# A change to a kernel

A Trainium2 kernel in Tile. Each change is traced through the code before it is run; then its result is given, and at the end why.

## The inputs

From the reference program:

~~~python
D_MODEL = 2048
BATCH = 1
SEQ = 256
DEPTH = 2
N_A_LAYERS = DEPTH // 2
N_B_LAYERS = DEPTH - N_A_LAYERS
EPS = 1e-6
GLA_HEADS = 4
GLA_KEY_DIM = D_MODEL // 2
GLA_VAL_DIM = D_MODEL
GLA_HEAD_K = GLA_KEY_DIM // GLA_HEADS
GLA_HEAD_V = GLA_VAL_DIM // GLA_HEADS
GLA_GATE_RANK = 16
GLA_GATE_NORMALIZER = 16.0
GLA_CHUNK = 64
MOBA_HEADS = 16
MOBA_HEAD_DIM = D_MODEL // MOBA_HEADS
MOBA_BLOCK = 256
MOBA_TOPK = 3
MOBA_Q_CHUNK = 32
REL_BUCKETS = 32
REL_MAX_DISTANCE = 128
FFN_HIDDEN = ((8 * D_MODEL // 3 + 255) // 256) * 256
CONV_WIDTH = 3
kernel_name = "yoco_gla_moba_convffn_t5bias"
_drawn_inputs = setup_inputs
def setup_inputs(seed: int = 0) -> dict:
    key = jax.random.key(seed)
    ks = jax.random.split(key, 21)
    f32 = jnp.float32
    def nrm(k, shape, scale):
        return jax.random.normal(k, shape, f32) * scale
    def gain(k, shape):
        return 1.0 + 0.02 * jax.random.normal(k, shape, f32)
    D, KD, VD, R = D_MODEL, GLA_KEY_DIM, GLA_VAL_DIM, GLA_GATE_RANK
    HD = MOBA_HEADS * MOBA_HEAD_DIM
    F = FFN_HIDDEN
    return {
        "x": nrm(ks[0], (BATCH, SEQ, D), 1.0),
        "gla_norm": gain(ks[1], (N_A_LAYERS, D)),
        "gla_w_in": nrm(ks[2], (N_A_LAYERS, D, 2 * KD + 2 * VD), D ** -0.5),
        "gla_gk_w1": nrm(ks[3], (N_A_LAYERS, D, R), D ** -0.5),
        "gla_gk_w2": nrm(ks[4], (N_A_LAYERS, R, KD), R ** -0.5),
        "gla_gk_b": nrm(ks[5], (N_A_LAYERS, KD), 0.1),
        "gla_o_norm": gain(ks[6], (N_A_LAYERS, GLA_HEAD_V)),
        "gla_w_out": nrm(ks[7], (N_A_LAYERS, VD, D), VD ** -0.5),
        "kv_norm": gain(ks[8], (D,)),
        "kv_w": nrm(ks[9], (D, 2 * HD), D ** -0.5),
        "k_norm_w": gain(ks[10], (MOBA_HEAD_DIM,)),
        "moba_norm": gain(ks[11], (N_B_LAYERS, D)),
        "moba_w_q": nrm(ks[12], (N_B_LAYERS, D, HD), D ** -0.5),
        "moba_q_norm": gain(ks[13], (N_B_LAYERS, MOBA_HEAD_DIM)),
        "moba_w_out": nrm(ks[14], (N_B_LAYERS, HD, D), HD ** -0.5),
        "rel_bias": nrm(ks[15], (REL_BUCKETS, MOBA_HEADS), 0.2),
        "ffn_norm": gain(ks[16], (DEPTH, D)),
        "ffn_w_up": nrm(ks[17], (DEPTH, D, 2 * F), D ** -0.5),
        "ffn_conv_w": nrm(ks[18], (DEPTH, CONV_WIDTH, 2 * F), CONV_WIDTH ** -0.5),
        "ffn_conv_b": nrm(ks[19], (DEPTH, 2 * F), 0.02),
        "ffn_w_down": nrm(ks[20], (DEPTH, F, D), F ** -0.5),
    }
def setup_inputs(seed=0):
    import zlib
    import numpy as np
    out = dict(_drawn_inputs(seed))
    spreads = {}
    factors = {'gla_o_norm': 4.389,
     'kv_norm': 8.0,
     'k_norm_w': 8.0,
     'moba_norm': 8.0,
     'moba_q_norm': 8.0,
     'ffn_norm': 3.051,
     'ffn_conv_b': 3.02,
     'rel_bias': 3.101}
    for name, (base, spread) in spreads.items():
        noise = np.random.default_rng([zlib.crc32(name.encode()), seed]).standard_normal(out[name].shape)
        drawn = base * np.exp(spread * noise) if base else spread * noise
        out[name] = __import__('jax').numpy.asarray(drawn.astype(out[name].dtype))
    for name, factor in factors.items():
        out[name] = (out[name] * factor).astype(out[name].dtype)
    return out
~~~

## The kernel

This version passes the check below. Parts that the changes do not touch are left out, as marked.

~~~python
import math
from contextlib import ExitStack, nullcontext
import concourse.bass as bass
import concourse.tile as tile
from concourse import mybir
from concourse._compat import with_exitstack
F32 = mybir.dt.float32
F32R = mybir.dt.float32r
I32 = mybir.dt.int32
AF = mybir.ActivationFunctionType
OP = mybir.AluOpType
AX = mybir.AxisListType
PSUM = bass.MemoryType.PSUM
DRAM = bass.MemoryType.DRAM
D = 2048
S = 256
KT = D // 128
NP = KT // 2
KD = 1024
VD = 2048
GH = 4
HV = VD // GH
MH = 16
F = 5632
FT = F // 128
EPS = 1e-6
NEG = -3.0e38
C_GN, C_KVN, C_MN, C_FN, C_ON, C_KN, C_QN, C_CW = 0, 16, 32, 48, 80, 84, 85, 86
C_CB = C_CW + 2 * 3 * 2 * FT
NC_COLS = C_CB + 2 * 2 * FT
def _order(text):
    words = text.replace("|", " ").split()
    return [(int(k.rstrip("+")), k.endswith("+")) for k in words], len(text.split("|")[1].split())
EARLY = (1, 3, 5, 7, 9, 11, 13)
ORDERS = {
    "go": [_order("0 1+ 2 3+ 4 | 5 6 7"), _order("0 2 1+ 3+ 4 | 5 6 7")],
    "dn0": [_order("0 2 4 6 8 1+ 10 3+ 12 5+ 14 7+ 16 9+ 17 11+ 13+ 18 15+ | 19 20 21"),
            _order("0 2 4 1+ 6 3+ 8 5+ 10 7+ 12 9+ 14 11+ 13+ 16 15+ 18 17+ 19 | 20 21")],
    "mo": [_order("0 2 1+ 3+ 4 | 5 6 7"), _order("0 2 1+ 3+ 4 | 5 6 7")],
    "dn1": [_order("0 2 4 6 8 1+ 10 3+ 12 5+ 14 7+ 16 9+ 17 11+ 13+ 18 15+ | 19 20 21"),
            _order("0 1+ 2 3+ 4 5+ 6 7+ 8 9+ 10 11+ 12 13+ 14 15+ 16 17+ 18+ | 19 20 21")],
    "kv": [_order("0 1 2 3+ 4 5+ | 6 7")],
    "k": [_order("0 1+ 2 3+ 4+ | 5 6 7")],
    "mq": [_order("0 1 2+ 3 4+ | 5 6 7")],
    "up": [_order("0 1 2 3+ 4 5+ | 6 7")] * 5,
    "g": [_order("0 2 5 1+ 3+ 4+ | 6 7")],
}
DIRECT = ("kv", "k", "mq", "g", "up")
BLOCKS = (0, 4, 8, 12, 16)
GROUPS = [j for j in range(FT // 2) if j not in BLOCKS and j - 1 not in BLOCKS]
TURNS = ((0, (1, 2)), (0, (1, 2)), (1, (0, 1)), (1, (0, 1)), (1, (1, 2)), (1, (1, 2)))
class WeightStream:
    AHEAD = 2
    def __init__(self, tc, raw, parts):
        self.tc, self.nc, self.raw, self.parts = tc, tc.nc, raw, parts
        self.chunks, self.halves = [], []
        self.tiles, self.split = {}, {}
        self.n_dma = self.n_split = 0
        self.cuts, self.lead, self.deep, self.free = {}, {}, set(), set()
        self.sums, self.slot, self.first = {}, None, []
        self.latest, self.low = [], None
    def add(self, w, g, cols):
        for c0 in range(0, cols, 2048):
            n = min(2048, cols - c0)
            for o in range(0, n, 1024):
                self.halves.append((len(self.chunks), o, "plain"))
            self.chunks.append((w, g, c0, n))
    def add_quads(self, w, g, order, deep, free):
        first = len(self.halves)
        for i, (_, seven) in enumerate(order[0]):
            c = len(self.chunks)
            self.halves += ([(c, 0, "b11"), (c, 1024, "wide"), (c, 0, "t13"), (c, 0, "t24")] if seven else
                            [(c, 0, "wide"), (c, 1024, "wide")])
            self.chunks.append((w, g, 2048 * i, 2048))
        if deep:
            self.deep.update(range(first, len(self.halves)))
        if free:
            self.free.update(range(first, len(self.halves)))
    def _dma(self, upto):
        while self.n_dma < min(upto, len(self.chunks)):
            w, g, c0, n = self.chunks[self.n_dma]
            t = self.raw.tile([128, 2048], F32, name="wraw")
            for a, b in self.cuts.get(self.n_dma, ((0, n),)):
                rows = w[g, 128 * c0:128 * (c0 + n)].rearrange("(p c) -> p c", p=128)
                self.nc.sync.dma_start(t[:, a:b], rows[:, a:b])
                for job in self.lead.get((self.n_dma, a), ()):
                    job()
            self.tiles[self.n_dma] = t
            self.n_dma += 1
    def _sums(self, c):
        V, src = self.nc.vector, self.tiles[c]
        t13, t24 = (self.slot([128, 1024], F32, k) for k in ("t13", "t24"))
        V.tensor_sub(t13, src[:, 512:1536], src[:, 0:1024])
        V.tensor_add(t24[:, :512], t13[:, 512:], src[:, :512])
        V.tensor_sub(t24[:, 512:], src[:, 1536:], t24[:, :512])
        self.sums[c] = {"t13": t13, "t24": t24}
    def behind(self):
        stack = ExitStack()
        for ins in self.latest:
            stack.enter_context(self.tc.issue_after(ins))
        return stack
    def in_order(self, n, engine):
        return self.tc.issue_after(self.latest[engine]) if n not in self.free and self.latest else nullcontext()
    def prefetch(self, i):
        nc = self.nc
        while self.n_split < len(self.halves):
            n = self.n_split
            c, o, kind = self.halves[n]
            if n > i + self.AHEAD + (kind != "plain") + 2 * (n in self.deep):
                break
            self._dma(c + 1)
            for c_, _, kind_ in self.halves[n:n + (5 if n in self.deep else 3)]:
                if kind_ == "b11" and c_ not in self.sums:
                    self._dma(c_ + 1)
                    self._sums(c_)
            src = self.sums[c][kind] if kind in ("t13", "t24") else self.tiles[c][:, o:o + 1024]
            if kind == "b11":
                src = src[:, :512]
            if kind != "plain" and n % 4 == 3 or n in self.deep and n % 2:
                hi, lo = self.slot([128, 1024], F32R, "whi"), self.slot([128, 1024], F32R, "wlo")
            else:
                hi = self.parts.tile([128, 1024], F32R, name="whi")
                lo = self.parts.tile([128, 1024], F32R, name="wlo")
            for a, b in ((0, 512), (512, 1024)) if n < 2 else ((0, src.shape[1]),):
                with self.tc.issue_after(self.first[min(n, 1)]) if n + a else nullcontext():
                    with self.in_order(n, 0):
                        one = nc.scalar.copy(hi[:, a:b], src[:, a:b])
                with self.in_order(n, 1) if n + a else self.tc.issue_after(self.low):
                    two = nc.vector.tensor_sub(lo[:, a:b], src[:, a:b], hi[:, a:b].bitcast(F32))
                self.latest = [one.ins, two.ins]
            self.split[n] = (hi, lo)
            self.n_split += 1
            if kind == "t24":
                del self.sums[c]
            if kind == "wide" and o == 1024 or kind == "plain" and (
                    self.n_split == len(self.halves) or self.halves[self.n_split][0] != c):
                del self.tiles[c]
                self._dma(c + 4)
    def get(self, i):
        self.prefetch(i)
        return self.split.pop(i)
@with_exitstack
def trunk(ctx: ExitStack, tc: tile.TileContext, xT, x0g, x_tok, cst, msk, w1p, w2a, w_k, w_qa, w_v2, w_v, w_gs, w_g, w_go,
          w_up0s, w_up0, w_dn0, w_kk, w_kv, w_kvs, w_mq, w_mqs, w_mo,
          w_up1s, w_up1, w_dn1, rel, onehot, out):
    nc = tc.nc
    V, A, T = nc.vector, nc.scalar, nc.tensor
    keep = ctx.enter_context(tc.tile_pool(name="keep", bufs=1))
    big = ctx.enter_context(tc.tile_pool(name="big", bufs=38))
    raw = ctx.enter_context(tc.tile_pool(name="raw", bufs=3))
    parts = ctx.enter_context(tc.tile_pool(name="parts", bufs=3))
    tmp = ctx.enter_context(tc.tile_pool(name="tmp", bufs=7))
    small = ctx.enter_context(tc.tile_pool(name="small", bufs=2))
    banks = ctx.enter_context(tc.tile_pool(name="banks", bufs=8, space=PSUM))
    dram = ctx.enter_context(tc.tile_pool(name="dram", bufs=1, space=DRAM))
    def slot(shape, dt, name):
        return big.tile(shape, dt, name=name, tag="slot")
    def temp(name, shape=(128, 2, S), dt=F32):
        return tmp.tile(list(shape), dt, name=name, tag="temp")
    def bank(name, shape):
        return banks.tile(list(shape), F32, name=name, tag="bank")
    def accs():
        return [bank(f"acc{t}", (128, 512)) for t in range(2)]
    ws = WeightStream(tc, raw, parts)
    plan = [(w_v2, 1, 16384), (w_v, 2, 8192), (w_k, "k", None), (w_qa, 2, 8192), (w_gs, "g", None), (w_g, 2, 8192), (w_go, "go", None),
            (w_up0s, w_up0, "up"), (w_dn0, "dn0", None),
            (w_mq, (0,), 8192), (w_mqs, "mq", None), (w_mq, (1,), 8192), (w_kk, 4, 8192), (w_kv, 2, 8192), (w_kvs, "kv", None), (w_mo, "mo", None),
            (w_up1s, w_up1, "up"), (w_dn1, "dn1", None)]
    for w, groups, cols in plan:
        if cols == "up":
            for J in range(FT // 2):
                if J in BLOCKS:
                    ws.add_quads(w, BLOCKS.index(J), ORDERS["up"][BLOCKS.index(J)], False, False)
                elif J in GROUPS:
                    ws.add(groups, GROUPS.index(J), 8192)
            continue
        if cols is None:
            for g, order in enumerate(ORDERS[groups]):
                ws.add_quads(w, g, order, groups in ("go", "mo"), groups == "mo")
            continue
        for g in range(groups) if isinstance(groups, int) else groups:
            ws.add(w, g, cols)
    ws.slot = slot
    hs = [slot([128, 2, 2, S], F32, f"h{p}") for p in range(NP // 2)]
    h = [hs[p // 2][:, p % 2] for p in range(NP)]
    cs = keep.tile([128, NC_COLS], F32, name="cs")
    mk = keep.tile([128, 256], F32, name="mk")
    ones = keep.tile([128, 128], F32R, name="ones")
    kqw = keep.tile([128, 1], F32, name="kqw")
    mhalf = keep.tile([128, 8], F32, name="mhalf")
    V.memset(ones.bitcast(F32), 1.0)
    idle = slot([128, 512], F32R, "idle")
    nc.gpsimd.memset(idle.bitcast(F32), 0.0)
    junk = bank("junk", (128, 512))
    for _ in range(9):
        T.matmul(junk, ones, idle, start=True, stop=True)
    V.memset(mhalf, -0.5)
    h0 = slot([128, 2, S + KT], F32, "h0")
    h[0] = h0[:, :, :S]
    gn = h0[:, 0, S:]
    def load_x(p, i=slice(0, 2), queue=nc.sync):
        return queue.dma_start(h[p][:, i], xT[p].rearrange("a (b c) -> a b c", b=2)[:, i])
    begun = A.dma_start(h0[:, 0], x0g)
    with tc.issue_after(begun.ins):
        begun = load_x(0, 1, A)
    with tc.issue_after(begun.ins):
        A.preload_act_table_set("natural_log_exp_and_others")
    ws.cuts = {0: ((0, 512), (512, 1024), (1024, 2048)), 1: ((0, 1024), (1024, 2048))}
    ws.lead[2, 0] = [lambda: nc.sync.dma_start(cs[:, :C_CW], cst[:, :C_CW])]
    for p, at in ((1, (0, 1024)), (2, (1, 1024)), (3, (2, 0)), (4, (3, 0)), (5, (4, 0)), (6, (5, 0)), (7, (6, 0))):
        ws.lead.setdefault(at, []).append(lambda p=p: load_x(p))
    w1f = slot([128, KT, 16], F32, "w1f")
    w2s = slot([17, KD], F32, "w2s")
    def load_rest():
        nc.sync.dma_start(w1f.rearrange("a b c -> a (b c)"), w1p)
        nc.sync.dma_start(w2s, w2a)
        nc.sync.dma_start(cs[:, C_CW:], cst[:, C_CW:])
        nc.sync.dma_start(mk, msk)
    def load_rows(c):
        xt.append(slot([128, 2, 512], F32, "xt"))
        nc.sync.dma_start(xt[c], x_tok[:, :, 512 * c:512 * c + 512].rearrange("t p f -> p t f"))
    xt = []
    for c in range(4):
        ws.lead.setdefault((5 + c, 0), []).append(lambda c=c: load_rows(c))
    ws.lead[9, 0] = [load_rest]
    ws._dma(3)
    ident = mk[:, 0:128]
    tri = mk[:, 128:256].bitcast(I32)
    def col(c):
        return gn[:, c - C_GN:c - C_GN + 1] if C_GN <= c < C_GN + KT else cs[:, c:c + 1]
    def make_xw(p, c, name, src):
        x = slot([128, 2, 2 * S], F32R, name)
        for i in range(2):
            n = col(c + 2 * p + i)
            if not ws.first:
                hi = V.tensor_scalar(x[:, i, :S], src[:, i, :], n, None, op0=OP.mult)
            else:
                hi = A.activation(x[:, i, :S], src[:, i, :], AF.Copy, scale=n)
            ws.first.append(hi.ins)
            lo = V.scalar_tensor_tensor(x[:, i, S:], src[:, i, :], n, x[:, i, :S].bitcast(F32),
                                        op0=OP.mult, op1=OP.subtract)
            ws.low = ws.low or lo.ins
        return x
    def spread_sum(ps, sq):
        halves_ = temp("sum_parts", dt=F32R)
        split(halves_[:, 0], halves_[:, 1], sq)
        for i in range(2):
            T.matmul(ps, ones, halves_[:, i], start=i == 0, stop=i == 1)
    cur = [0]
    later = []
    def after(steps, job):
        later.append((cur[0] + steps, job))
    def step():
        due = [job for at, job in later if at <= cur[0]]
        later[:] = [(at, job) for at, job in later if at > cur[0]]
        for job in due:
            job()
        halves_ = ws.get(cur[0])
        cur[0] += 1
        return halves_
# ... lines 261 to 277 left out
    def behind(job):
        with ws.behind():
            job()
# ... lines 281 to 287 left out
        def rounded():
            c = slot([128, 4, 2, 128], F32R, "comb")
            split(c[:, :, 0], c[:, :, 1], t)
            into[k] = c
# ... lines 292 to 295 left out
    def combine_parts(k, xs, into, wait=0):
        t = temp("whole")
        V.tensor_add(t, xs[k][:, :, :S], xs[k][:, :, S:])
        combine(k, [(t[:, i, :128], t[:, i, 128:]) for i in range(2)], into, wait)
    def combine_late(k, xs, into, far=False):
        behind(lambda: combine_parts(k, xs, into, 5 if far else 2))
    def combine_far(k, xs, into):
        combine_late(k, xs, into, True)
    def sevens(name):
        return {k for order, _ in ORDERS[name] for k, seven in order if seven}
    def down(name, xs, combos, res, done, jobs, only=None):
        for b, (order, n_tail) in enumerate(ORDERS[name]):
# ... lines 308 to 312 left out
            for k in new:
                at = next(i for i, (k_, _) in enumerate(order) if k_ == k)
                back, make = {"dn": (4, combine_far), "up": (2, combine_late), "kv": (3, combine_late)}.get(
                    name[:2], (2, combine_parts))
                todo.setdefault(max(at - back, 0), []).append(lambda k=k, make=make: make(k, xs, combos))
# ... lines 318 to 323 left out
            def prods(*todo, apart=()):
                w = step()
                for n, _, _ in todo:
                    if n not in p:
                        p[n] = bank(f"p{n}", (128, 512))
                turns = [(xi, wi, job) for xi, wi in ((0, 0), (1, 0), (0, 1)) for job in todo]
                if apart:
                    turns.sort(key=lambda turn: apart.index(turn[2][0]))
                for xi, wi, (n, x, f) in turns:
                    left[n] -= 1
                    T.matmul(p[n], x[xi], w[wi][:, 512 * f:512 * f + 512], start=n not in begun, stop=left[n] == 0)
                    begun.add(n)
            def part(k, i, t):
                x = xs[k][:, i, 128 * t:]
                return x[:, :128], x[:, S:S + 128]
            def comb(k, f):
                return combos[k][:, f, 0], combos[k][:, f, 1]
# ... lines 341 to 400 left out
    def rows(xs):
        return lambda kt: xs[kt // 2][:, kt % 2, :]
    def split(dst_hi, dst_lo, src):
        A.copy(dst_hi, src)
        V.tensor_sub(dst_lo, src, dst_hi.bitcast(F32))
    class Norm:
        def __init__(self, c, name, woven=False):
            self.c, self.name, self.is_woven, self.xs = c, name, woven, []
            self.ss = small.tile([128, 2, 4], F32, name="ss_n")
        def operand(self, p, src):
            self.xs.append(make_xw(p, self.c, self.name, src))
        def square(self, t, c, src):
            A.activation(temp("junk", (128, 512)), src, AF.Square, accum_out=self.ss[:, t, c:c + 1])
        def close(self):
            m = small.tile([128, 2], F32, name="m_n")
            self.col = small.tile([128, 2], F32, name="col_n")
            V.tensor_reduce(m, self.ss, axis=AX.X, op=OP.add)
            V.tensor_scalar(m, m, 1.0 / D, EPS, op0=OP.mult, op1=OP.add)
            nc.gpsimd.tensor_tensor(self.col, m, mhalf[:, :2], op=OP.pow)
        def weave(self):
            self.woven = small.tile([128, 2], F32, name="woven_n")
            for t in range(2):
                for i in range(4):
                    q = 2 * (i % 2) + t
                    A.copy(self.woven[32 * i:32 * i + 32, t:t + 1], self.col[32 * q:32 * q + 32, i // 2:i // 2 + 1])
        def spread(self, to):
            d = temp("diag", (128, 2, 128))
            for t in range(2):
                V.tensor_scalar(d[:, t], ident, self.col[:, t:t + 1], None, op0=OP.mult)
            ps = bank("row", (128, S))
            spread_sum(ps, d.rearrange("p a b -> p (a b)"))
            A.copy(to, ps[:to.shape[0]])
# ... lines 433 to 447 left out
    def split_rows(v, src, scale):
        A.activation(v[:, 0, :], src, AF.Copy, scale=scale)
        V.scalar_tensor_tensor(v[:, 1, :], src, scale, v[:, 0, :].bitcast(F32), op0=OP.mult, op1=OP.subtract)
    def v_out(v, ps, n):
        r0, r1 = (n.col[:, t:t + 1] for t in range(2))
        split_rows(v[0], ps[0], r0)
        A.activation(v[1], ps[1], AF.Copy, scale=r1)
    def mix(out_, v, n, ph, pl, p1):
        vh, vl = v[0][:, 0, n:n + 128], v[0][:, 1, n:n + 128]
        T.matmul(out_, vh, ph, start=True, stop=False)
        T.matmul(out_, vh, pl, start=False, stop=False)
        T.matmul(out_, vl, ph, start=False, stop=False)
        T.matmul(out_[:, 128:], v[1][:, n:n + 128], p1, start=False, stop=True)
    def turned(name, groups, a=4, t=2):
        scratch_ = dram.tile([groups, 4, 32, 4, a * t * 32], F32, name=name)
        def fresh():
            return slot([128, 4, a, t, 32], F32, "z")
        def square(z, src, t):
            V.transpose(z[:, :, :, t].rearrange("p q a c -> p a q c"), src.rearrange("p (a q c) -> p a q c", q=4, c=32))
        def store(g, z):
            nc.gpsimd.dma_start(scratch_[g].rearrange("i r q x -> (i r) (q x)"),
                                z.rearrange("p q a t c -> p (q a t c)"))
        def load(g):
            f = slot([128, 4, a * t * 32], F32, "turned")
            for q in range(4):
                nc.gpsimd.dma_start(f[32 * q:32 * q + 32], scratch_[g][:, :, q].rearrange("i r x -> r i x"))
            return f.rearrange("p i (a t c) -> p a t i c", a=a, t=t)
        def through(g, z, jobs, fetch=2):
            got = {}
            after(1, lambda: store(g, z))
            after(fetch, lambda: got.update(f=load(g)))
            def run(job):
                with ws.behind():
                    job(got["f"])
            for lag, job in jobs:
                after(lag, lambda job=job: run(job))
# ... lines 484 to 509 left out
    def gate_logits(hd):
        gp = bank("gk", (128, 2, S))
        for i in range(2):
            T.matmul(gp[:, i, :], w2t[:, (2 * hd + i) * 128:(2 * hd + i + 1) * 128], zst,
                     start=True, stop=True)
        gp = gp.rearrange("p a b -> p (a b)")
        A.activation(la[hd // 2][:, hd % 2], gp, AF.Abs)
        A.activation(ng[hd // 2][:, hd % 2], gp, AF.Relu, scale=-1.0 / 16.0)
    def gate_decay():
        for i in range(2):
            A.activation(la[i], la[i], AF.Exp, scale=-1.0)
        for i in range(2):
            A.activation(la[i], la[i], AF.Ln, bias=1.0)
            V.scalar_tensor_tensor(la[i], la[i], -1.0 / 16.0, ng[i], op0=OP.mult, op1=OP.subtract)
        for hd in range(GH):
            V.tensor_tensor_scan(bt[hd // 2][:, hd % 2], smask, la[hd // 2][:, hd % 2], 0.0, OP.mult, OP.add)
    def gate_split():
        for i in range(2):
            split(w1s[i][:, :, :16], w1s[i][:, :, 32:48], w1f[:, 8 * i:8 * i + 8, :])
        A.copy(w2t[0:17], w2s)
        A.copy(w2t[64:81], w2s)
        V.tensor_sub(w2t[32:49], w2s, w2t[0:17].bitcast(F32))
    def v_gla(hd, ps):
        for t in range(2):
            split_rows(vg[hd][t], ps[t], nrm.col[:, t:t + 1])
# ... lines 535 to 543 left out
        after(0, lambda hd=hd, ps=ps: v_gla(hd, ps))
    def chunks(t):
        return t.rearrange("p a (c j) -> p a c j", j=64)
    def tiles(t):
        return t.rearrange("p a (c j) -> p a c j", j=128)
    kie, qq, dec = [], [], []
    def blocks(t):
        return t.rearrange("p (t i c) -> p t i c", t=2, i=4)
    def ordered(name, f, scale):
        w = temp(name)
        for i in range(2):
            A.activation(blocks(w[:, i]), f[:, i], AF.Copy, scale=scale[i] if isinstance(scale, list) else scale)
        return w
    def chunks(t):
        return t.rearrange("p a (c j) -> p a c j", j=64)
    def tiles(t):
        return t.rearrange("p a (c j) -> p a c j", j=128)
    kie, qq, dec = [], [], []
    def keys(hd, f):
        k = ordered("k", f, 1.0)
        b = bcum[hd]
        d = small.tile([128, 2, 4], F32, name="dec", bufs=4)
# ... lines 566 to 582 left out
    def queries(hd, f):
        q = ordered("q", f, 1.0)
        eb = temp("eb")
        A.activation(eb, bcum[hd], AF.Exp)
        qk = qq[hd]
        V.tensor_mul(qk[:, :, :S], q, eb)
        A.copy(qk[:, :, 256:320], qk[:, :, 128:192])
        V.tensor_mul(qk[:, :, 320:384], qk[:, :, 192:256], dec[hd][:, :, 2:3].to_broadcast([128, 2, 64]))
    def evacuated(ps, scale):
        z = fresh()
        for t in range(2):
            tok = temp("tok", (128, 512))
            A.activation(tok, ps[t], AF.Copy, scale=scale[:, t:t + 1])
            square(z, tok, t)
        return z
    fresh, square, through = turned("keys", 2)
    zs = {}
    def key_rows(t, g, x):
        if t == 0:
            zs[g] = fresh()
        A.activation(x, x, AF.Copy, scale=nrm.col[:, t:t + 1])
        square(zs[g], x, t)
        if t:
            through(g, zs[g], [(8 + i, lambda f, hd=2 * g + i, i=i: keys(hd, f[:, 2 * i:2 * i + 2]))
                               for i in range(2)])
# ... lines 608 to 621 left out
        at = att[:, hd % 2, :]
# ... lines 623 to 628 left out
    def gla_values(hd):
        p, v = heads[hd].pop("p"), vg[hd]
        o = slot([128, 2, 512], F32, "o")
        ss = small.tile([128, 2], F32, name="ss_o", bufs=4)
# ... lines 633 to 639 left out
        r = small.tile([128, 2], F32, name="r_o", bufs=4)
# ... lines 641 to 643 left out
    col16 = small.tile([128, 2], F32, name="col16", bufs=1)
# ... lines 645 to 656 left out
    def gated(c, f):
        g = ordered("g", f[:, 2 * (c % 2):], [col(C_ON + 2 * (c % 2) + i) for i in range(2)])
        gx = slot([128, 2, 2 * S], F32R, "go")
        split(gx[:, :, :S], gx[:, :, S:], g)
        if c in sevens("go"):
            combine(c, [(g[:, i, :128], g[:, i, 128:]) for i in range(2)], go_sums)
        go.append(gx)
    def gate(hd, ps):
        z = fresh()
        for t in range(2):
            g = temp("tok", (128, 512))
            A.activation(g, ps[t], AF.Silu, scale=nrm.col[:, t:t + 1])
            V.scalar_tensor_tensor(g, heads[hd]["o"][:, t, :], heads[hd]["r"][:, t:t + 1], g,
                                   op0=OP.mult, op1=OP.mult)
            square(z, g, t)
        return z
    fresh, square, through = turned("gates", GH)
    zg = {}
    def gate_rows(t, hd, g):
        if t == 0:
            zg[hd] = fresh()
        A.activation(g, g, AF.Silu, scale=nrm.col[:, t:t + 1])
        V.scalar_tensor_tensor(g, heads[hd]["o"][:, t, :], heads[hd]["r"][:, t:t + 1], g, op0=OP.mult, op1=OP.mult)
        square(zg[hd], g, t)
        if t:
            through(hd, zg[hd], [(8 + hd + 2 * i, lambda f, c=2 * hd + i: gated(c, f)) for i in range(2)])
# ... lines 683 to 686 left out
    def lag_of(J):
        if J + 1 in BLOCKS:
            order, n_tail = ORDERS["up"][BLOCKS.index(J + 1)]
            pairs = sum(seven for _, seven in order)
            return 2 * len(order) + 2 * pairs if pairs > 1 else 2 * (len(order) - n_tail) + 2 * pairs + 2
        if J - 1 in BLOCKS:
            return 13
        return 9 if J < FT // 2 - 2 else 7
    def ffn(layer, nrm, then):
# ... lines 696 to 699 left out
        turned = dram.tile([FT // 2, 16, 32, 4, 64], F32, name=f"turned{layer}")
        def square(ps):
            z = slot([128, 16, 2, 32], F32, "z")
            for t in range(2):
                tok = temp("tok", (128, 512))
                A.activation(tok, ps[t], AF.Copy, scale=nrm.woven[:, t:t + 1])
                V.transpose(z[:, :, t, :], tok.rearrange("p (a b) -> p a b", b=32))
            return z
        def store(J, z):
            nc.gpsimd.dma_start(turned[J].rearrange("(a i) r q c -> (i r) a (q c)", a=4),
                              z.rearrange("p (a q) t c -> p a (q t c)", a=4))
        def load(J):
            f = slot([128, 4, S], F32, "upT")
            for q in range(4):
                nc.gpsimd.dma_start(f[32 * q:32 * q + 32].rearrange("p a (i c) -> p (a i) c", i=4),
                                  turned[J][:, :, q, :].rearrange("a r c -> r a c"))
            return f
        def taps(j, t, au):
            for i in range(2):
                n = i * FT + j
                A.activation(au[i][:, j % 2, :], t[:, i, :], AF.Identity, bias=col(cb + n),
                             scale=col(cw + 2 * 2 * FT + n))
            for i in range(2):
                n = i * FT + j
                u = au[i][:, j % 2]
                V.scalar_tensor_tensor(u[:, 1:], t[:, i, :S - 1], col(cw + 2 * FT + n), u[:, 1:],
                                       op0=OP.mult, op1=OP.add)
                V.scalar_tensor_tensor(u[:, 2:], t[:, i, :S - 2], col(cw + n), u[:, 2:],
                                       op0=OP.mult, op1=OP.add)
        def product(au):
            A.activation(au[0], au[0], AF.Silu)
            V.tensor_mul(au[0], au[0], au[1])
        def hidden(J, au):
            hid.append(slot([128, 2, 2 * S], F32R, "hid"))
            split(hid[-1][:, :, :S], hid[-1][:, :, S:], au[0])
            if J in EARLY:
                combine(J, [(au[0][:, i, :128], au[0][:, i, 128:]) for i in range(2)], sums, 1)
        def convolve(J, t):
            au = temp("gate"), temp("value")
            behind(lambda: taps(2 * J, t[:, 0:2, :], au))
            after(2, lambda: behind(lambda: taps(2 * J + 1, t[:, 2:4, :], au)))
            after(3, lambda: behind(lambda: product(au)))
            after(4, lambda: behind(lambda: hidden(J, au)))
        f, first = {}, {}
        def onto(J, z):
            lag = lag_of(J)
            after(1, lambda: store(J, z))
            after(max(lag - 7, 2), lambda: f.update({J: load(J)}))
            after(lag, lambda: convolve(J, f[J]))
        def up_rows(t, J, x):
            if t == 0:
                first[J] = slot([128, 16, 2, 32], F32, "z")
            A.activation(x, x, AF.Copy, scale=nrm.woven[:, t:t + 1])
            V.transpose(first[J][:, :, t, :], x.rearrange("p (a b) -> p a b", b=32))
            if t:
                onto(J, first[J])
        x_sums = {}
        for J in range(FT // 2):
            if J in BLOCKS:
                b = BLOCKS.index(J)
                down("up", nrm.xs, x_sums, None, lambda t, c, x: up_rows(t, J + c - 2 * b, x), {}, b)
            elif J in GROUPS:
                onto(J, gemm_tok(xs, 1, square))
        then(hid, sums)
    def scratch(name):
        t = dram.tile([2, 128, D], F32, name=name)
        return lambda a, c: t[a, :, 512 * c:512 * c + 512]
    def onward(nrm, keep_row, parked=None):
        sums = {}
        def done(t, c, x):
            sums[t, c] = x
            nc.gpsimd.dma_start(keep_row(t, c), x)
            nrm.square(t, c, x)
# ... lines 773 to 787 left out
    def middle(name, xs, combos, res, nrm, keep_row, at, feature_major, parked=None):
        done, back = onward(nrm, keep_row, parked)
        jobs = {}
        for q, (b, i) in enumerate(at):
            jobs.setdefault(b, {}).setdefault(i, []).append(lambda q=q: back(q))
        down(name, xs, combos, res, done, jobs)
        for q in range(len(at), NP):
            after(1 if feature_major else q - 3, lambda q=q: back(q))
        after(2 if feature_major else 3, nrm.close)
        if feature_major:
            after(3, nrm.weave)
    rows1, rows2, rows3 = scratch("rows1"), scratch("rows2"), scratch("rows3")
    hspill = dram.tile([NP, 128, 2 * S], F32, name="hspill")
    def from_input(t, c):
        return x_tok[t, :, 512 * c:512 * c + 512]
    def last_down(hid, sums):
        def done(t, c, x):
            (A if t and c % 2 else nc.sync).dma_start(out[t, :, 512 * c:512 * c + 512], x)
        down("dn1", hid, sums, rows3, done, {})
# ... lines 807 to 813 left out
    bscr = dram.tile([MH, 384], F32, name="bscr")
    def bias_inputs():
        oh = slot([32, 384], F32, "oh")
        rl = small.tile([32, MH], F32, name="rl", bufs=1)
        nc.gpsimd.dma_start(oh, onehot)
        nc.gpsimd.dma_start(rl, rel)
        bias_from.extend((oh, rl))
    def bias_rows():
        oh, rl = bias_from
        bp = bank("biasrow", (MH, 384))
        T.matmul(bp, rl, oh, start=True, stop=True)
        brow = temp("brow", (MH, 384))
        A.copy(brow, bp)
        V.memset(brow[:, 0:127], NEG)
        nc.gpsimd.dma_start(bscr, brow)
    def bias_load(g):
        t = slot([128, 4, S], F32, "bias")
        s = bscr[:]
        nc.gpsimd.dma_start(t, bass.AP(tensor=s.tensor, offset=s.offset + 4 * g * 384,
                                       ap=[[1, 128], [384, 4], [1, S]]))
        bias.append(t)
    head_z, head_square, head_through = turned("heads", 8)
    def head_rows(t_, sq, t, src):
        r = n_q.col[:, t:t + 1]
        A.activation(sq[:, t, :], src, AF.Square, scale=r)
        A.activation(t_[:, t, :], src, AF.Copy, scale=r)
    def head_norm(ps, name):
        t_, sq = slot([128, 2, 512], F32, name), slot([128, 2, 512], F32, "hsq")
        for t in range(2):
            head_rows(t_, sq, t, ps[t])
        return head_scaled(t_, sq)
    def head_scaled(t_, sq):
        ss = small.tile([128, 8], F32, name="ss")
        V.tensor_reduce(ss, sq.rearrange("p t (h d) -> p (t h) d", d=128), axis=AX.X, op=OP.add)
        V.tensor_scalar(ss, ss, 1.0 / 128, EPS, op0=OP.mult, op1=OP.add)
        rr = small.tile([128, 8], F32, name="rr")
        nc.gpsimd.tensor_tensor(rr, ss, mhalf, op=OP.pow)
        u = t_.rearrange("p t (h d) -> p (t h) d", d=128)
        V.tensor_mul(u, u, rr[:, :, None].to_broadcast([128, 8, 128]))
        z = head_z()
        for t in range(2):
            head_square(z, t_[:, t], t)
        return z
    def features(x, f, scale, t0):
        A.activation(f[0].rearrange("p a (i c) -> p a i c", i=4), x[:, :, 0], AF.Copy, scale=scale)
        for c in range(2):
            w = temp("feat", (128, 2, S - 128 * t0))
            for i in range(2):
                A.activation(w[:, i].rearrange("p (t i c) -> p t i c", i=4, c=32), x[:, 2 * c + i, t0:], AF.Copy,
                             scale=scale)
            split(f[1][c][:, :, 0, :], f[1][c][:, :, 1, :], w)
# ... lines 865 to 867 left out
    def softmax(hd):
# ... lines 869 to 875 left out
        st = small.tile([128, 4], F32, name="st")
# ... lines 877 to 895 left out
    def spread_weights(hd, f):
        if hd % 8 == 0:
            p1s.append(slot([128, 8, 128], F32, "p1"))
        if hd % 2 == 0:
            p0s.append(slot([128, 2, 2, S], F32R, "p0"))
        hi, lo = (p0s[-1][:, hd % 2, i].rearrange("p (a i c) -> p a i c", a=2, i=4) for i in range(2))
        split(hi, lo, f[:, :2])
        A.copy(p1s[-1][:, hd % 8].rearrange("p (i c) -> p i c", i=4), f[:, 2])
# ... lines 904 to 914 left out
            def sums():
                with ws.behind():
                    combine(p, [(w[:, i, :128], w[:, i, 128:]) for i in range(2)], ox_sums)
# ... lines 918 to 926 left out
    def fetch(m):
        hf.append(slot([128, 2, 2, S], F32, "hf"))
        for q in (0, 1):
            nc.gpsimd.dma_start(hf[m][:, q], hspill[2 * m + q].rearrange("a (b c) -> a b c", b=2))
# ... lines 931 to 936 left out
    def q_features(g, z):
        if g % 2 == 0:
            q8.append(slot([128, 8, 128], F32, "q0"))
        q1 = slot([128, 4, 2, 128], F32R, "q1")
        f = (q8[-1][:, g % 2 * 4:g % 2 * 4 + 4], (q1[:, 0:2], q1[:, 2:4]))
        qf.append(f)
        head_through(g, z, [(11, lambda x: features(x, f, 1.0, 1))])
    def q_rows(t, c, x):
        if t == 0:
            rows_of[c] = slot([128, 2, 512], F32, "q"), slot([128, 2, 512], F32, "hsq")
        head_rows(*rows_of[c], t, x)
        if t:
            q_features(1 + c, head_scaled(*rows_of[c]))
# ... lines 950 to 963 left out
    def v_tiles():
        if len(vm) % 2 == 0:
            vm1.append(slot([128, 2, 512], F32, "vm1"))
        vm.append((slot([128, 2, 512], F32R, "vm0"), vm1[-1][:, len(vm) % 2, :]))
    def v_uses():
        for c in range(2):
            after(3 + c, lambda v=vm[-1], p=2 * len(vm) - 2 + c: values(v, p))
    def v_rows(t, c, x):
        if t == 0:
            v_tiles()
            split_rows(vm[-1][0], x, n_q.col[:, 0:1])
        else:
            A.activation(vm[-1][1], x, AF.Copy, scale=n_q.col[:, 1:2])
            v_uses()
# ... lines 978 to 985 left out
def _chunks(w):
    import numpy as np
    g, _, n = w.shape
    full = n // 2048 * 2048
    body = w[:, :, :full].reshape(g, 128, full // 2048, 2048).transpose(0, 2, 1, 3).reshape(g, -1)
    return np.ascontiguousarray(np.concatenate([body, w[:, :, full:].reshape(g, -1)], axis=1))
def _groups(w, width):
    k, n = w.shape
    return _chunks(w.reshape(k // 128, 128, n // width, width).transpose(2, 1, 0, 3)
                   .reshape(n // width, 128, -1))
def _both_groups(w):
    k, _ = w.shape
    return _chunks(w.reshape(k // 256, 2, 128, 2, 512).transpose(2, 0, 3, 1, 4).reshape(1, 128, -1))
def _quads(w, orders):
    import numpy as np
    k, n = w.shape
    q = w.reshape(k // 256, 2, 128, n // 1024, 2, 512).transpose(3, 2, 0, 1, 4, 5)
    q = np.stack([q[..., 0, 0, :], q[..., 0, 1, :], q[..., 1, 1, :], q[..., 1, 0, :]], axis=3)
    rows_ = []
    for g, (order, n_tail) in enumerate(orders):
        body, tail = (q[g][:, [k for k, _ in part]] for part in (order[:-n_tail], order[-n_tail:]))
        tail = tail[:, :, [0, 3, 1, 2]].reshape(128, n_tail, 2, 2, 512).transpose(0, 2, 1, 3, 4)
        rows_.append(np.concatenate([body.reshape(128, -1), tail.reshape(128, -1)], axis=1))
    return _chunks(np.stack(rows_))
def _pairs(w):
    k, n = w.shape
    return w.reshape(k, 2, n // 256, 128).transpose(0, 2, 1, 3).reshape(k, n)
def _columns(w, starts, width):
    import numpy as np
    w = _pairs(w)
    return np.concatenate([w[:, 512 * j:512 * j + width] for j in starts], axis=1)
def _buckets():
    import numpy as np
    d = np.arange(256)
    big = 16 + (np.log(np.maximum(d, 1).astype(np.float32) / np.float32(16))
                / np.float32(math.log(8.0)) * np.float32(16)).astype(np.int32)
    b = np.where(d < 16, d, np.minimum(big, 31))
    oh = np.zeros((32, 384), np.float32)
    oh[b, 127 + d] = 1.0
    return oh
def kernel(**inputs):
# ... lines 1027 to 1030 left out
    def cols(v):
        return np.ascontiguousarray(v.reshape(-1, 128).T)
    def slab(t):
        return np.ascontiguousarray(t.reshape(NP, 2, 128, S).transpose(0, 2, 1, 3)).reshape(NP, 128, 2 * S)
# ... lines 1035 to 1043 left out
    arrays = {
# ... lines 1045 to 1057 left out
        "w_go": _quads(a["gla_w_out"][0], ORDERS["go"]),
        "w_up0s": _quads(_columns(a["ffn_w_up"][0], BLOCKS, 1024), ORDERS["up"]),
        "w_up0": _groups(_columns(a["ffn_w_up"][0], GROUPS, 512), 512),
        "w_dn0": _quads(a["ffn_w_down"][0], ORDERS["dn0"]),
# ... lines 1062 to 1066 left out
        "w_mo": _quads(a["moba_w_out"][0], ORDERS["mo"]),
        "w_up1s": _quads(_columns(a["ffn_w_up"][1], BLOCKS, 1024), ORDERS["up"]),
        "w_up1": _groups(_columns(a["ffn_w_up"][1], GROUPS, 512), 512),
        "w_dn1": _quads(a["ffn_w_down"][1], ORDERS["dn1"]),
# ... lines 1071 to 1074 left out
    args = [nc.dram_tensor(n, v.shape, mybir.dt.from_np(v.dtype), kind="ExternalInput").ap()
            for n, v in arrays.items()]
    args.append(nc.dram_tensor("out_0_dram", (2, 128, D), F32, kind="ExternalOutput").ap())
# ... lines 1078 to 1083 left out
~~~

## The check

Each version is built for the chip and then run in the instruction-level simulator with its race detector on. The run must end, and the outputs must be finite and agree with the reference within bounds. A version can fail by a data race, a semaphore race, a deadlock, NaN or inf, wrong values, a read of memory that it has not written, or a refusal by the build. The simulator fills memory that was never written with NaN and refuses most reads of bytes that still belong to an earlier tile. Tile gives a tile its slot at its first write; tiles of one tag take their slots in the order in which the code first writes them, while other ready work may be reordered; a deadlock over slots is found when the kernel is built.

## Change 1, to the kernel above

~~~diff
--- before.py
+++ after.py
@@ -42,11 +42,11 @@
     "kv": [_order("0 1 2 3+ 4 5+ | 6 7")],
     "k": [_order("0 1+ 2 3+ 4+ | 5 6 7")],
     "mq": [_order("0 1 2+ 3 4+ | 5 6 7")],
-    "up": [_order("0 1 2 3+ 4 5+ | 6 7")] * 5,
+    "up": [_order("0 1 2 3+ 4 5+ | 6 7")] * 5 + [_order("0 1 2 4 3+ 6 5+ | 7")],
     "g": [_order("0 2 5 1+ 3+ 4+ | 6 7")],
 }
 DIRECT = ("kv", "k", "mq", "g", "up")
-BLOCKS = (0, 4, 8, 12, 16)
+BLOCKS = (0, 4, 8, 12, 16, 19)
 GROUPS = [j for j in range(FT // 2) if j not in BLOCKS and j - 1 not in BLOCKS]
 TURNS = ((0, (1, 2)), (0, (1, 2)), (1, (0, 1)), (1, (0, 1)), (1, (1, 2)), (1, (1, 2)))
 class WeightStream:
~~~

### Trace

1. Hunk one, `"up"`: a sixth order is appended, `"0 1 2 4 3+ 6 5+ | 7"` with one tail quad. It sets the layout of `w_up0s`/`w_up1s` and the kinds of weight halves. Hunk two, `BLOCKS`: 19 is added. J=19 and J=20 leave `GROUPS` (12 entries become 10), and `lag_of` and the loop in `ffn` change for J=18..20. Tag "slot" (38 buffers) and `x_sums` are touched.

2. Do host layout and stream agree? `_columns(..., BLOCKS, 1024)` takes columns 9728..10751 of 11264 for J=19, which is in range. `_quads` pairs six groups with six orders. `add_quads` gives six plain quads times 2 halves plus two `+` quads times 4, so 20 halves over 8 chunks. `GROUPS` is 2,3,6,7,10,11,14,15,18,21 on both sides. Indices agree.

3. Does `hid` still append in J order? Let c=0 be the end of group 18. `lag_of(18)`: 19 is in BLOCKS and pairs=2, giving 2*8+2*2=20, so convolve at 20. J=19 finishes near c=19 with lag 9, so 28. J=20 finishes near 20 with lag 13, so 33. J=21 finishes near 28 with lag 7, so 35. Each `hidden` follows 4 later, so the order holds. Loads come at `max(lag - 7, 2)`, after the stores at 1.

4. Does the new order need new sums? Its sevens are 3 and 5, those of the other blocks, so `x_sums` holds the same two tiles. They must now live until block 19. The body of `down` is partly left out; its `for k in new` and `combos` are printed.

5. How many slots are live inside block 19? Every tile counted is 4 KiB under tag "slot". `nrm.xs`: 8, all needed by J=21. `x_sums`: 2. `sums` for EARLY 1,3,5,7,9,11,13: 7, needed by the down projection. That makes 17.

6. Which `hid` tiles exist? Block 16 ends at c=-8. J=15 convolves there and appends at c=-4. J=16 finishes near c=-10, convolves near -1 and appends near 3. J=17 finishes at -8, loads `upT` at -2, runs taps at 5 and 7, and appends at 9. So for c=4..7 there are 17 `hid` (0..16) plus `upT` of 17. Total 17+17+1=35.

7. What does the stream add? Block halves are 0..7 plain quads, 8..11 the `3+` quad, 12..13, 14..17 the `5+` quad, 18..19. `prefetch` looks at `halves[n:n + 3]`, so `_sums` for quad 3 runs at n=6, near c=3, and takes `t13` and `t24`: 37. `t13` stays until half 10 is split, `t24` until half 11.

8. Then `n % 4 == 3` takes `whi` and `wlo` from `self.slot`. Halves before `w_up0s`: 16+16+22+16+22+16+40=148, a multiple of 4. In layer 0 the cases are relative halves 3,7,11,15,19. Half 7 is split at c=4 (AHEAD 2 plus 1): 37+2=39 against 38. If `hid` of 16 slips one step, this would just fit at 38.

9. Layer 1 checks the margin. dn0 adds 60+62=122 halves and the streams between add multiples of 4, so its base is 2 mod 4 and the cases are relative 1,5,9,13,17. Half 9 is split at c=6, with `t13`/`t24` live, 17 `hid` live, and `upT` of 17 waiting for its second taps at c=7. Again 39, with more room in timing.

10. Can the excess wait harmlessly? The only tile of these soon freed is `upT` of 17. Its taps run as `behind(lambda: taps(...))`, and `behind` enters `issue_after` for `ws.latest`, the newest split. The taps on ScalarE and VectorE are thus queued behind the `wlo` subtraction, which waits for the slot that those taps would free. `t24` is released only by half 11, still later. That closes a cycle.

11. Does the same count refute the old code? In old block 16 at c=8, where half 11 is split, `hid` is 15 (0..14) and no `upT` is live: 17+15+2+2=36. It fits, and the old tail had plain groups without `t13`/`t24`.

12. Other places: PSUM use per block is that of the earlier blocks, and `taps` and `up_rows` are index-driven. A tail of one quad passes through unseen lines of `down`, so nothing is claimed there.

13. Forecast: slot demand in block 19 should exceed 38 by one while the releasing taps are ordered behind the waiting split, so a slot deadlock at build is expected. The uncertainty is the exact step at which unseen `down` lines hand over rows, and the margin is one slot.

Verdict before the run: it deadlocks (chance of passing: 30 in 100).

### Result

The version deadlocked.

~~~text
DeadlockException: Deadlock detected!
Tile wraw_6824 (needed by I-6825, InstDMACopy from kernel.py::85) is waiting for a slot of tag 'wraw' (without tag= or offset=, a tile's tag is its name) of pool 'raw' (bufs=3); all of that tag's slots are held by wraw_6686, wraw_6735, wraw_6782.
Tile wlo_6821 (needed by I-6823, InstTensorTensor from kernel.py::129) is waiting for a slot of tag 'slot' of pool 'big' (bufs=38); all of that tag's slots are held by comb_3399, comb_3466, comb_4061, comb_4473, comb_4790, comb_5202, comb_5519, comb_5931, comb_6248, hid_3885, hid_4031, hid_4124, hid_4449, hid_4614, hid_4760, hid_4853, hid_5178, hid_5343, hid_5489, hid_5582, hid_5907, hid_6072, hid_6218, hid_6311, hid_6636, hid_6796, t13_6799, t24_6800, upT_6677, whi_6820, xw_2880, xw_2890, xw_3152, xw_3162, xw_3240, xw_3250, xw_3308, xw_3318.
If the tiles on a line above must be live at the same time, raise bufs= for their tag or give some of them another tag.
  line 1078, in kernel: with tile.TileContext(nc, schedule_with_timeline_sim=True) as tc:
~~~

## Trying a fix

Steps 5 to 10 found this fault. Tag 'slot' of pool 'big' (bufs=38) is held by 8 xw, 9 comb, 17 hid, t13, t24, upT and whi_6820, and wlo_6821 waits as the 39th. A repair must keep fewer early sums alive through block 19.

~~~diff
--- before.py
+++ after.py
@@ -32,5 +32,5 @@
     words = text.replace("|", " ").split()
     return [(int(k.rstrip("+")), k.endswith("+")) for k in words], len(text.split("|")[1].split())
-EARLY = (1, 3, 5, 7, 9, 11, 13)
+EARLY = (1, 3, 5, 7, 9)
 ORDERS = {
     "go": [_order("0 1+ 2 3+ 4 | 5 6 7"), _order("0 2 1+ 3+ 4 | 5 6 7")],
~~~

Dropping 11 and 13 from EARLY turns nine comb tiles into seven, so the jam at 39 becomes 37 of 38 in both layers. The down projections then likely build those two sums through combine_far, as they must for 15, after the xw tiles are gone and well before use. New risks are temp pressure there, an unseen use of EARLY, and a later slot jam around the uploads of J=18 to 21. Chance of passing: 77 in 100.

The patched version passed the check.

The pass confirms that fewer early sums let both layers build with all six blocks kept. The patch cures the fault: two slots are really freed in block 19. It gives up forming the sums of 11 and 13 early. That `down` builds them later through `combine_far` was a guess at left-out lines. By the count, removing 13 alone gives exactly 38, untested. The try's "must" is too strict: any change that brings the live tiles at that split to 38 or fewer, or frees the release from the waiting split, would also end this wait. The patched version was not run on a chip.

## Why change 1 failed

The deciding rule, from the code and the message, is that a slot wait cannot end if all of that tag's slots are held and every release that could free one is ordered behind it. Before the change the last block with extra sums was 16, where two fewer `hid` and no `upT` were alive at c=8, so step 11 counts 36 slots. The groups after it took `whi` and `wlo` from `parts` alone, so none of their splits could wait for tag "slot".

On a chip. The build stops while the instructions are being ordered, so no program exists and nothing reaches a chip.

The trace in hindsight. The verdict holds, but one sentence of step 10 is wrong in a detail. `issue_after` orders only instructions of the named instruction's own engine, so the ScalarE taps are queued behind the copy into `whi`, and only the VectorE taps behind the `wlo` subtraction. Apart from this and the remark of step 8 named below, steps 5 to 8 and 10 decided it.

Step 8's half 7 is the likely stopping point. The result settles its doubt about `hid` of J=16, since 17 `hid` are held. Its remark that a slip of one step would fit is wrong: `step` runs its due jobs before `ws.get`, so a `hid` appended at c=4 would still be written before half 7 is split. Step 9's layer 1 count was not tested at 39. The patched version builds both layers, which fits that count less two.

The hand-over steps for J=16 and J=17 rested on unseen lines of `down`.

To carry over. When a block with extra operand tiles is added or moved later in a loop that accumulates results in the same slot tag, add up the live tiles at its weight splits. Then check whether the next release is ordered by `issue_after` behind the split that waits.
